# A change to a kernel

A Trainium2 kernel in Tile for eight cores. Each change is traced through the code before it is run; then its result is given, and at the end why.

## The inputs

From the reference program:

~~~python
D_MODEL = 1024
BATCH = 1
SEQ = 2048
DEPTH = 1
N_MIXERS = 4
N_HEADS = 16
HEAD_DIM = D_MODEL // N_HEADS
D_FF = ((8 * D_MODEL // 3 + 127) // 128) * 128
SHORT_CONV_K = 3
CONFORMER_K = 31
FFN_CONV_K = 3
FOX_Q_BLOCK = 128
MOBA_BLOCK = 256
MOBA_TOPK = 3
MOBA_Q_CHUNK = 64
ALIBI_MAX_EXP = 8.0
RMS_EPS = 1e-6
LN_EPS = 1e-5
NEG_INF = -1e30
kernel_name = 'hybrid_interleaved_conv_fox_moba_block'
_drawn_inputs = setup_float32
def setup_float32(seed: int = 0) -> dict:
    key = jax.random.key(0)
    ks = iter(jax.random.split(key, 40))
    f32 = jnp.float32
    D = D_MODEL
    def w(shape, fan_in, mult=1.0):
        return jax.random.normal(next(ks), shape, f32) * (mult * fan_in ** -0.5)
    def gain(shape):
        return 1.0 + 0.02 * jax.random.normal(next(ks), shape, f32)
    def bias(shape):
        return 0.02 * jax.random.normal(next(ks), shape, f32)
    n_a, n_b, n_c, n_d = [len(range(m, DEPTH, N_MIXERS)) for m in range(N_MIXERS)]
    return {
        'x': jax.random.normal(next(ks), (BATCH, SEQ, D), f32),
        'c': jax.random.normal(next(ks), (BATCH, D), f32),
        'ln_mix_g': gain((DEPTH, D)),
        'ln_ffn_g': gain((DEPTH, D)),
        'ada_w': w((DEPTH, D, 6 * D), D, 0.5),
        'ada_b': bias((DEPTH, 6 * D)),
        'ffn_up': w((DEPTH, D, 2 * D_FF), D),
        'ffn_conv': w((DEPTH, FFN_CONV_K, D_FF), FFN_CONV_K),
        'ffn_down': w((DEPTH, D_FF, D), D_FF),
        'sc_in': w((n_a, D, 3 * D), D),
        'sc_conv': w((n_a, SHORT_CONV_K, D), SHORT_CONV_K),
        'sc_out': w((n_a, D, D), D),
        'cf_in': w((n_b, D, 2 * D), D),
        'cf_dw': w((n_b, CONFORMER_K, D), CONFORMER_K),
        'cf_dw_b': bias((n_b, D)),
        'cf_ln_g': gain((n_b, D)),
        'cf_ln_b': bias((n_b, D)),
        'cf_out': w((n_b, D, D), D),
        'fox_in': w((n_c, D, 3 * D + N_HEADS), D),
        'fox_bf': jax.random.uniform(next(ks), (n_c, N_HEADS), f32, 1.0, 4.0),
        'fox_qn': gain((n_c, HEAD_DIM)),
        'fox_kn': gain((n_c, HEAD_DIM)),
        'fox_out': w((n_c, D, D), D),
        'moba_in': w((n_d, D, 3 * D), D),
        'moba_qn': gain((n_d, HEAD_DIM)),
        'moba_kn': gain((n_d, HEAD_DIM)),
        'moba_out': w((n_d, D, D), D),
    }
def setup_float32(seed=0):
    import zlib
    import numpy as np
    out = dict(_drawn_inputs(seed))
    spreads = {}
    factors = {'ln_mix_g': 4.511, 'ln_ffn_g': 39.138}
    for name, (base, spread) in spreads.items():
        noise = np.random.default_rng([zlib.crc32(name.encode()), seed]).standard_normal(out[name].shape)
        drawn = base * np.exp(spread * noise) if base else spread * noise
        out[name] = jnp.asarray(drawn.astype(out[name].dtype))
    for name, factor in factors.items():
        out[name] = (out[name] * factor).astype(out[name].dtype)
    return out
def setup_inputs():
    return {k: jnp.asarray(v).astype(jnp.bfloat16) for k, v in setup_float32(0).items()}
~~~

## The kernel

This version passes the check below.

~~~python
import concourse.bass as bass
import concourse.tile as tile
from concourse import mybir
from concourse.libnrt import PhysicalAddress
from concourse.masks import make_identity
from concourse.replica_groups import get_dma_mask_from_physical, logical_to_physical_core_id
BF = mybir.dt.bfloat16
F32 = mybir.dt.float32
ACT = mybir.ActivationFunctionType
ALU = mybir.AluOpType
D = 1024
DFF = 2816
NJ = DFF // 128
RMS_EPS = 1e-6
GROUPS = [list(range(8))]
PIECES = ((0, 0, 512), (0, 512, 512), (1, 0, 256), (1, 256, 256), (1, 512, 256), (1, 768, 128), (1, 896, 128))
def input_shard_spec():
    return {}
def kernel(tc, ins, outs):
    nc = tc.nc
    x = ins["x"][0]
    out = outs[0][0]
    with (
        tc.sbuf_pool(name="cst", bufs=1) as cst,
        tc.sbuf_pool(name="wk", bufs=1) as wk,
        tc.sbuf_pool(name="tmp", bufs=3) as tmp,
        tc.sbuf_pool(name="wpool", bufs=1) as wp,
        tc.psum_pool(name="psum", bufs=8) as pp,
        tc.manual_schedule(engines={mybir.EngineType.PE, mybir.EngineType.SP}),
    ):
        def psum(dt=F32):
            return pp.tile([128, 512 if dt == F32 else 1024], dt, name="ps", tag="ps")
        def after(load, inst):
            tc.add_manual_dep(
                load.ins, inst.ins.name,
                mybir.DependencyInfo(mybir.DependencyClass.Sync, mybir.DependencyReason.DATA),
                reason="order",
            )
        def to_all(cc, sem, dst, src):
            for arm in tc.SwitchCoreId([mybir.EngineType.Pool], n=128):
                rank = arm.logical % 8
                me = logical_to_physical_core_id(arm.logical)
                peers = [logical_to_physical_core_id(arm.logical - rank + r) for r in range(8)]
                masks = [get_dma_mask_from_physical(me, p) if p != me else 0xFFFF for p in peers]
                free, engines = set(range(16)), {}
                for p, m in sorted(zip(peers, masks), key=lambda pm: bin(pm[1]).count("1")):
                    pick = sorted(e for e in free if m >> e & 1)[:2]
                    free -= set(pick)
                    engines[p] = sum(1 << e for e in pick)
                send = []
                for p in peers:
                    to = PhysicalAddress.from_phys(p)
                    send.append(
                        bass.RemoteDMATransfer(
                            dma_engine_mask=engines[p], src=src,
                            dst=bass.Dst(dst(rank), rid=to.rid, pnc=to.pnc, write_sem=sem.sem),
                        )
                    )
                cc.remote_dma_fused(send)
        c_sb = cst.tile([128, 8], BF, name="c_sb")
        ada1 = cst.tile([128, 8, 256], BF, name="ada1")
        xin = [wk.tile([128, D], BF, name=f"x{t}", tag="e2k", bufs=4) for t in range(2)]
        xh = wk.tile([32, 128], BF, name="xh")
        rows = cst.tile([98, 128], BF, name="rows")
        b1 = cst.tile([2, 128], BF, name="b1")
        b2 = cst.tile([4, 128], BF, name="b2")
        lnm = cst.tile([8, 128], BF, name="lnm")
        ada_w = ins["ada_w"][0].rearrange("(p j) n -> p j n", j=8)
        sc_in = ins["sc_in"][0].rearrange("(k p) n -> p k n", p=128)
        off = {"b": 0, "c": D, "x": 2 * D}
        win = {}
        def load_in(typ, half, q=None, ks=(0, 8)):
            if (typ, half) not in win:
                win[typ, half] = wp.tile([128, 8, 512], BF, name="wbig", tag="wbig", bufs=6)
            o, n = (0, 512) if q is None else (q * 256, 256)
            c0 = off[typ] + half * 512 + o
            k0, k1 = ks
            return nc.sync.dma_start(
                out=win[typ, half][:, k0:k1, o : o + n], in_=sc_in[:, k0:k1, c0 : c0 + n]
            )
        for arm in tc.SwitchCoreId([mybir.EngineType.SP], n=128):
            rank = arm.logical % 8
            r0, c0 = rank * 256, rank * 256
            h0 = (r0 + 2044) % 2048
            nc.sync.dma_start(out=xin[1][:], in_=x[r0 + 128 : r0 + 256, :])
            nc.sync.dma_start(out=c_sb[:], in_=ins["c"][0].rearrange("(p j) -> p j", j=8))
            nc.sync.dma_start(out=xin[0][:], in_=x[r0 : r0 + 128, :])
            nc.sync.dma_start(out=xh[:], in_=x[h0 : h0 + 4, :].rearrange("t (k p) -> (t k) p", p=128))
            nc.sync.dma_start(out=ada1[:, 0:6], in_=ada_w[:, 0:6, c0 : c0 + 256])
            nc.sync.dma_start(out=b1[:], in_=ins["ada_b"][0][c0 : c0 + 256].rearrange("(r c) -> r c", c=128))
            nc.sync.dma_start(out=ada1[:, 6:8], in_=ada_w[:, 6:8, c0 : c0 + 256])
            nc.sync.dma_start(out=lnm[:], in_=ins["ln_mix_g"][0].rearrange("(k p) -> k p", p=128))
            load_in("c", 0, 0)
        pid = nc.vector.partition_id()
        m1 = cst.tile([128, 16], F32, name="m1")
        m2 = cst.tile([32, 128], BF, name="m2")
        xT = wk.tile([128, 8, 272], BF, name="xT")[:, :, 12:272]
        hT = wk.tile([128, 8, 272], BF, name="hT")[:, :, 12:272]
        with tc.collective(replica_groups=GROUPS, shared_outs=[m1[:], m2[:]], sems=2) as cc:
            with tc.manual_schedule(
                engines={mybir.EngineType.DVE, mybir.EngineType.Activation, mybir.EngineType.Pool}
            ):
                warm = cst.tile([128, 256], BF, name="warm")
                nc.vector.memset(warm[:], 0.0)
                ident = cst.tile([128, 128], BF, name="ident")
                make_identity(nc, ident[:])
                identf = cst.tile([128, 128], F32, name="identf")
                ones = cst.tile([128, 128], BF, name="ones")
                nc.vector.memset(ones[:], 1.0 / D)
                mhalf = cst.tile([128, 4], F32, name="mhalf")
                nc.vector.memset(mhalf[:], -0.5)
                maskt = cst.tile([128, 8], F32, name="maskt")
                nc.vector.memset(maskt[:], 1.0)
                nc.vector.memset(maskt[:, 0:1], 0.0)
                mask = cst.tile([128, 1], F32, name="mask")
                nc.vector.tensor_copy(identf[:], ident[:])
                nc.vector.tensor_copy(mask[:], maskt[:, bass.ds(pid, 1)])
                cs = cst.tile([128, 8], BF, name="cs")
                nc.scalar.activation(cs[:], warm[:, 0:8], ACT.Silu)
                ps_w, misc = psum(), psum()
                ps_n = [psum() for _ in range(4)]
                def squares(t, n):
                    junk = tmp.tile([128, 768], BF, name="junk", tag="f4")
                    junk2 = tmp.tile([128, 512], BF, name="junk2", tag="ta")
                    ma = wk.tile([128, 1], F32, name=f"ma{t}")
                    mb = wk.tile([128, 1], F32, name=f"mb{t}")
                    nc.scalar.activation(junk[:, 0:n], xin[t][:, 0:n], ACT.Square, scale=1.0 / 32.0, accum_out=ma[:])
                    nc.vector.scalar_tensor_tensor(
                        junk2[:, 0 : 1024 - n], xin[t][:, n:1024], 1.0 / D, xin[t][:, n:1024], ALU.mult, ALU.mult,
                        accum_out=mb[:],
                    )
                    return ma, mb
                def inv_rms(ma, mb, name):
                    ms = wk.tile([128, 1], F32, name=f"ms_{name}")
                    nc.vector.scalar_tensor_tensor(ms[:], ma[:], RMS_EPS, mb[:], ALU.add, ALU.add)
                    r = wk.tile([128, 1], F32, name=f"r_{name}")
                    nc.gpsimd.tensor_tensor(r[:], ms[:], mhalf[:, 0:1], ALU.pow)
                    return r
                def diag(r, eng=nc.vector):
                    n = r.shape[0]
                    dg = wk.tile([n, n], BF, name=f"dg_{r.name}")
                    made = eng.tensor_scalar(dg[:], ident[0:n, 0:n], r[:], None, ALU.mult)
                    return dg, made
                def raw(t, ps, ks=range(8)):
                    for k in ks:
                        nc.tensor.transpose(
                            ps[:, k * 128 : k * 128 + 128], xin[t][:, k * 128 : (k + 1) * 128], ident[:]
                        )
                def raw_out(t, ps):
                    nc.scalar.activation(
                        xT[:, :, 4 + t * 128 : 132 + t * 128], ps[:].rearrange("p (k t) -> p k t", k=8), ACT.Copy
                    )
                def normed_at(t, k):
                    if k == 0:
                        return ps_w[:, 256 + 128 * t : 384 + 128 * t]
                    at = 256 * (k % 4 // 2) + 128 * t
                    return ps_n[2 * (k // 4) + k % 2][:, at : at + 128]
                def normed(t, dg, ks=range(8)):
                    for k in ks:
                        nc.tensor.matmul(
                            normed_at(t, k),
                            lhsT=xin[t][:, k * 128 : (k + 1) * 128], rhs=dg[:], start=True, stop=True,
                        )
                def halo(c0, rhs):
                    nc.tensor.matmul(misc[:, c0 : c0 + 32], lhsT=xh[:], rhs=rhs, start=True, stop=True)
                    return misc[:, c0 : c0 + 32].rearrange("p (t k) -> p k t", k=8)
                four = wk.tile([32, 4], F32, name="four")
                nc.vector.tensor_reduce(
                    four[:], identf[0:32, 0:32].rearrange("p (t k) -> p t k", k=8), mybir.AxisListType.X, ALU.add
                )
                same = wk.tile([32, 32], F32, name="same")
                nc.vector.tensor_copy(
                    same[:].rearrange("p (t k) -> p t k", k=8), four[:].unsqueeze(2).to_broadcast([32, 4, 8])
                )
                ps_x = [psum(BF), psum(BF)]
                def matvec(js):
                    for h in range(2):
                        for j in js:
                            mv = nc.tensor.matmul(
                                ps_n[3][:, 32 * h : 32 * h + 32], lhsT=ada1[:, j, h * 128 : h * 128 + 128],
                                rhs=cs[:, j : j + 1].to_broadcast([128, 32]),
                                start=False, stop=j == 7, skip_group_check=True,
                            )
                    return mv
                raw(1, ps_x[1])
                sq1 = squares(1, 570)
                nc.scalar.activation(cs[:], c_sb[:], ACT.Silu)
                r1 = inv_rms(*sq1, "1")
                raw(0, ps_x[0], range(6))
                xhT = halo(0, ident[0:32, 0:32])
                sqh = wk.tile([32, 1], F32, name="sqh")
                junkh = wk.tile([32, 128], BF, name="junkh")
                nc.vector.scalar_tensor_tensor(junkh[:], xh[:], 1.0 / D, xh[:], ALU.mult, ALU.mult, accum_out=sqh[:])
                nc.tensor.matmul(ps_n[1][0:32, 0:1], lhsT=same[:], rhs=sqh[:], start=True, stop=True)
                r0 = inv_rms(*squares(0, 600), "0")
                msh = wk.tile([32, 1], F32, name="msh")
                nc.vector.tensor_scalar(msh[:], ps_n[1][0:32, 0:1], RMS_EPS, None, ALU.add)
                nc.scalar.activation(xT[:, :, 0:4], xhT, ACT.Copy)
                rh = wk.tile([32, 1], F32, name="rh")
                nc.gpsimd.tensor_tensor(rh[:], msh[:], mhalf[0:32, 0:1], ALU.pow)
                dg1, _ = diag(r1)
                nc.tensor.matmul(
                    ps_n[3][:, 0:64].rearrange("p (h n) -> p h n", h=2), lhsT=b1[:],
                    rhs=ident[0:2, 0:2].unsqueeze(2).to_broadcast([2, 2, 32]), start=True, stop=False, skip_group_check=True
                )
                m1_soon = matvec(range(6))
                matvec(range(6, 8))
                m1c = cst.tile([128, 2], F32, name="m1c")
                m1_ready = nc.vector.tensor_copy(m1c[:], ps_n[3][:, 0:64].rearrange("p (h n) -> p h n", h=2)[:, :, 0])
                to_all(cc, cc.sems[0], lambda r: m1[:, 2 * r : 2 * r + 2], m1c[:])
                cc.wait_inc(cc.sems[0], 16, acquire=[m1[:]])
                dg0, _ = diag(r0)
                nc.tensor.matmul(misc[:, 96:104], lhsT=lnm[:], rhs=ident[0:8, 0:8], start=True, stop=True)
                gm = cst.tile([128, 8], F32, name="gm")
                nc.vector.tensor_copy(gm[:], misc[:, 96:104])
                dgh, _ = diag(rh)
                normed(1, dg1, (0, 1, 3))
                normed(0, dg0, (0, 1, 3))
                normed(1, dg1, (2,))
                xnhp = halo(32, dgh[:])
                xnh = wk.tile([128, 8, 4], F32, name="xnh")
                nc.scalar.activation(xnh[:], xnhp, ACT.Copy, scale=mask[:])
                normed(1, dg1, (5, 7, 4, 6))
                normed(0, dg0, (2, 5, 7, 4, 6))
                gs1 = cst.tile([128, 8], F32, name="gs1")
                sh1 = m1
                nc.vector.scalar_tensor_tensor(gs1[:], m1[:, 8:16], 1.0, gm[:], ALU.add, ALU.mult)
                sh1m = wk.tile([128, 8], F32, name="sh1m")
                nc.vector.tensor_scalar(sh1m[:], sh1[:, 0:8], mask[:], None, ALU.mult)
                def modulated(k):
                    at = 256 * (k % 4 // 2)
                    src = ps_w[:, 256:512] if k == 0 else ps_n[2 * (k // 4) + k % 2][:, at : at + 256]
                    dst = hT[:, k, 4:260]
                    if k % 2 == 0:
                        nc.vector.tensor_scalar(dst, src, gs1[:, k : k + 1], sh1[:, k : k + 1], ALU.mult, ALU.add)
                    else:
                        nc.scalar.activation(
                            dst, src, ACT.Identity, bias=sh1[:, k : k + 1], scale=gs1[:, k : k + 1]
                        )
                hh = wk.tile([128, 8, 4], F32, name="hh")
                nc.gpsimd.tensor_tensor(hh[:], xnh[:], gs1[:].unsqueeze(2).to_broadcast([128, 8, 4]), ALU.mult)
                nc.gpsimd.tensor_tensor(
                    hT[:, :, 0:4], hh[:], sh1m[:].unsqueeze(2).to_broadcast([128, 8, 4]), ALU.add
                )
                for k in range(8):
                    modulated(k)
                raw_out(1, ps_x[1])
                ident_d = cst.tile([128, 128], BF, name="ident_d")
                nc.vector.tensor_scalar(ident_d[:], ident[:], float(D), None, ALU.mult)
            nc.sync.dma_start(out=rows[0:24], in_=ins["sc_conv"][0].rearrange("t (k p) -> (t k) p", p=128))
            nc.sync.dma_start(out=rows[24:32], in_=ins["ln_ffn_g"][0].rearrange("(k p) -> k p", p=128))
            nc.sync.dma_start(out=rows[32:98], in_=ins["ffn_conv"][0].rearrange("t (k p) -> (t k) p", p=128))
            after(load_in("x", 0, 0, (0, 4)), m1_soon)
            load_in("x", 0, 0, (4, 8))
            load_in("c", 0, 1)
            load_in("x", 0, 1)
            ada2 = wp.tile([128, 8, 512], BF, name="ada2", tag="L8", bufs=4, padded_shape=[128, 8, 528])
            for q in range(2):
                load_in("c", 1, q)
                for ks in ((0, 4), (4, 8)):
                    load_in("x", 1, q, ks)
            pid_sp = nc.sync.partition_id()
            nc.sync.dma_start(
                out=b2[:],
                in_=ins["ada_b"][0][bass.ds(pid_sp * 512 + 2048, 512)].rearrange("(r c) -> r c", c=128),
            )
            nc.sync.dma_start(
                out=ada2[:],
                in_=ada_w[:, :, bass.ds(pid_sp * 512 + 2048, 512)],
            )
            load_in("b", 0)
            for q in range(2):
                load_in("b", 1, q)
            up = ins["ffn_up"][0].rearrange("(k p) n -> p k n", p=128)
            down = ins["ffn_down"][0].rearrange("(k p) n -> p k n", p=128)
            wu = {}
            wd = []
            def load_ffn(qs):
                for q in qs:
                    for typ, o in (("u", 0), ("g", DFF)):
                        w = wp.tile([128, 8, 256], BF, name="wup", tag="wup", bufs=11)
                        nc.sync.dma_start(out=w[:], in_=up[:, :, o + q * 256 : o + q * 256 + 256])
                        wu[typ, q] = w
                    for i in {4: (0,), 5: (1,), 6: (2,), 9: (3,), 10: (4, 5)}.get(q, ()):
                        n = min(4, NJ - 4 * i)
                        w = wp.tile([128, 4, D], BF, name="wbig", tag="wbig", bufs=6)
                        nc.sync.dma_start(out=w[:, :n], in_=down[:, 4 * i : 4 * i + n, :])
                        wd.append(w)
            def mm_in(ps, typ, j, k, a=0, b=260):
                nc.tensor.matmul(
                    ps[:, 0 : b - a], lhsT=win[typ, j // 4][:, k, (j % 4) * 128 : (j % 4) * 128 + 128],
                    rhs=hT[:, k, a:b], start=k == 0, stop=k == 7,
                )
            cv = wp.tile([128, 8, 264], F32, name="cv", tag="L8", bufs=4)[:, :, 0:258]
            def conv_mix(j, pc, px):
                cx = tmp.tile([128, 260], BF, name="cx")
                nc.scalar.activation(cx[:], pc[:, 0:260], ACT.Copy)
                p = tmp.tile([128, 260], F32, name="p", tag="ta")
                nc.vector.tensor_tensor(p[:], px[:, 0:260], cx[:], ALU.mult)
                t1 = tmp.tile([128, 258], F32, name="t1", tag="tb")
                nc.scalar.activation(t1[:], p[:, 2:260], ACT.Copy, scale=cols[:, 16 + j : 17 + j])
                t2 = tmp.tile([128, 258], F32, name="t2", tag="tc")
                nc.vector.scalar_tensor_tensor(t2[:], p[:, 1:259], cols[:, 8 + j : 9 + j], t1[:], ALU.mult, ALU.add)
                nc.vector.scalar_tensor_tensor(cv[:, j, :], p[:, 0:258], cols[:, j : j + 1], t2[:], ALU.mult, ALU.add)
            cols = cst.tile([128, 98], F32, name="cols")
            grp = {("c", j): psum() for j in (0, 1)}
            def first_in(typ, ks):
                for k in ks:
                    for j in (0, 1):
                        mm_in(grp[typ, j], typ, j, k)
            first_in("c", (0, 1))
            raw(0, ps_x[0], range(6, 8))
            raw_out(0, ps_x[0])
            first_in("c", (2,))
            grp.update({("x", j): psum() for j in (0, 1)})
            first_in("x", (0, 1))
            for k in range(3, 8):
                first_in("c", (k,))
                first_in("x", (k - 1,))
            first_in("x", (7,))
            ps_r = psum()
            nc.tensor.matmul(ps_r[:, 0:98], lhsT=rows[:], rhs=ident[0:98, 0:98], start=True, stop=True)
            nc.vector.tensor_copy(cols[:], ps_r[:, 0:98])
            for j in (0, 1):
                conv_mix(j, grp["c", j], grp["x", j])
            for j in range(2, 8):
                pc, px = psum(), psum()
                for k in range(8):
                    mm_in(pc, "c", j, k)
                if j == 7:
                    ps_m2 = psum()
                    for b in range(4):
                        for i in range(8):
                            nc.tensor.matmul(
                                ps_m2[:, b : b + 1], lhsT=ada2[:, i, b * 128 : b * 128 + 128], rhs=cs[:, i : i + 1],
                                start=i == 0, stop=i == 7,
                            )
                    m2c = cst.tile([128, 4], BF, name="m2c")
                    nc.vector.tensor_copy(m2c[:], ps_m2[:, 0:4])
                for k in range(8):
                    mm_in(px, "x", j, k)
                conv_mix(j, pc, px)
                if j == 7:
                    ps_t2 = psum(BF)
                    nc.tensor.transpose(ps_t2[0:4, 0:128], m2c[:], ident[:])
                    m2s = cst.tile([4, 128], BF, name="m2s")
                    m2_ready = nc.vector.tensor_tensor(m2s[:], ps_t2[0:4, 0:128], b2[:], ALU.add)
                    to_all(cc, cc.sems[1], lambda r: m2[4 * r : 4 * r + 4, :], m2s[:])
                    cc.wait_inc(cc.sems[1], 16, acquire=[m2[:]])
                    wout = []
                    sc_out = ins["sc_out"][0].rearrange("(k p) n -> p k n", p=128)
                    for half in range(2):
                        w = wp.tile([128, 8, 512], BF, name=f"wout{half}", tag="L8", bufs=4)
                        for o in (0, 256):
                            c0 = half * 512 + o
                            ld = nc.sync.dma_start(out=w[:, :, o : o + 256], in_=sc_out[:, :, c0 : c0 + 256])
                            if c0 == 256:
                                after(ld, m2_ready)
                        wout.append(w)
                    load_ffn(range(8))
        gat = wk.tile([128, 8, 272], BF, name="gat")[:, :, 14:272]
        spans = ((0, 130), (130, 258))
        def b_block(h, j):
            a, b = spans[h]
            pb = psum()
            for k in range(8):
                mm_in(pb, "b", j, k, a + 2, b + 2)
            return nc.vector.tensor_tensor(gat[:, j, a:b], pb[:, 0 : b - a], cv[:, j, a:b], ALU.mult)
        for j in range(8):
            b_block(0, j)
        for j in range(2):
            b_block(1, j)
        ps_c2 = psum(BF)
        nc.tensor.transpose(ps_c2[:, 0:32], m2[:], ident[0:32, 0:32])
        mod2 = cst.tile([128, 32], F32, name="mod2")
        nc.vector.tensor_copy(mod2[:], ps_c2[:, 0:32])
        gs2 = cst.tile([128, 8], F32, name="gs2")
        nc.vector.scalar_tensor_tensor(gs2[:], mod2[:, 16:24], 1.0, cols[:, 24:32], ALU.add, ALU.mult)
        sh2 = mod2[:, 8:16]
        row2 = nc.dram_tensor("row2", [8, 128], BF)
        nc.gpsimd.dma_start(out=row2[:], in_=m2[24:32, :])
        gt1 = mod2[:, 0:8]
        x1T = wk.tile([128, 8, 272], BF, name="x1T")[:, :, 14:272]
        h2T = wk.tile([128, 8, 272], BF, name="h2T")[:, :, 14:272]
        sqs = [wk.tile([128, 8, 130], BF, name=f"sq{h}") for h in range(2)]
        part = [wk.tile([128, 2, 130], F32, name=f"part{h}") for h in range(2)]
        def out_proj(h, j):
            a, b = spans[h]
            py = psum()
            for k in range(8):
                nc.tensor.matmul(
                    py[:, 0 : b - a], lhsT=wout[j // 4][:, k, (j % 4) * 128 : (j % 4) * 128 + 128],
                    rhs=gat[:, k, a:b], start=k == 0, stop=k == 7,
                )
            nc.vector.scalar_tensor_tensor(
                x1T[:, j, a:b], py[:, 0 : b - a], gt1[:, j : j + 1], xT[:, j, 2 + a : 2 + b], ALU.mult, ALU.add
            )
            nc.scalar.activation(sqs[h][:, j, 0 : b - a], x1T[:, j, a:b], ACT.Square)
            n = b - a
            if j == 3:
                nc.gpsimd.tensor_tensor(
                    part[h][:, :, 0:n], sqs[h][:, 0:2, 0:n], sqs[h][:, 2:4, 0:n], ALU.add
                )
            if j == 5:
                nc.gpsimd.tensor_tensor(
                    sqs[h][:, 4:6, 0:n], part[h][:, :, 0:n], sqs[h][:, 4:6, 0:n], ALU.add
                )
        sh2m = cst.tile([128, 8], F32, name="sh2m")
        nc.vector.tensor_scalar(sh2m[:], sh2, mask[:], None, ALU.mult)
        def spread_diag(r, h):
            diag = wk.tile([128, 128], BF, name=f"diag{h}")
            (nc.gpsimd if h else nc.vector).tensor_scalar(diag[:], ident_d[:], r[:], None, ALU.mult)
            return diag
        def ssq(h):
            s0 = 2 if h == 0 else 0
            ps = psum()
            for j in range(4, 8):
                nc.tensor.matmul(ps[:, 0:1], lhsT=sqs[h][:, j, s0 : s0 + 128], rhs=ones[:, 0:1], start=j == 4, stop=j == 7)
            if h == 0:
                nc.tensor.matmul(ps[:, 8:16], lhsT=ones[:], rhs=sqs[0][:, 4:8, 0:2], start=True, stop=True)
            ms = wk.tile([128, 1], F32, name=f"n_ms{h}")
            r = wk.tile([128, 1], F32, name=f"n_r{h}")
            nc.vector.tensor_scalar(ms[:], ps[:, 0:1], RMS_EPS, None, ALU.add)
            nc.gpsimd.tensor_tensor(r[:], ms[:], mhalf[:, 0:1], ALU.pow)
            if h == 1:
                return r
            diag = spread_diag(r, 0)
            if h == 0:
                mb = wk.tile([128, 2], F32, name="n_mb")
                nc.vector.tensor_reduce(
                    mb[:], ps[:, 8:16].rearrange("p (k t) -> p t k", k=4), mybir.AxisListType.X, ALU.add
                )
                mbe = wk.tile([128, 2], F32, name="n_mbe")
                nc.vector.tensor_scalar(mbe[:], mb[:], RMS_EPS, None, ALU.add)
                rb = wk.tile([128, 2], F32, name="rb")
                nc.gpsimd.tensor_tensor(rb[:], mbe[:], mhalf[:, 0:2], ALU.pow)
            return diag, rb
        def spread(diag, h):
            ps = psum()
            nc.tensor.matmul(ps[:, 0:128], lhsT=ones[:], rhs=diag[:], start=True, stop=True)
            bs = wk.tile([128, 128], F32, name=f"bs{h}")
            nc.scalar.activation(bs[:], ps[:, 0:128], ACT.Copy)
            return ps, bs
        def before(r):
            u = wk.tile([128, 8, 2], F32, name="u")
            first = nc.vector.tensor_tensor(
                u[:], x1T[:, :, 0:2], r[:].unsqueeze(1).to_broadcast([128, 8, 2]), ALU.mult
            )
            after(first, last_gat)
            v = wk.tile([128, 8, 2], F32, name="v")
            nc.vector.scalar_tensor_tensor(
                v[:], u[:], mask[:], gs2[:].unsqueeze(2).to_broadcast([128, 8, 2]), ALU.mult, ALU.mult
            )
            nc.vector.tensor_tensor(
                h2T[:, :, 0:2], v[:], sh2m[:].unsqueeze(2).to_broadcast([128, 8, 2]), ALU.add
            )
        def modulate(h, k, bc):
            a, b = (2, 130) if h == 0 else spans[1]
            on_pool = k in ((5, 7) if h == 0 else (1, 3, 5, 7))
            t = tmp.tile([128, 128], F32, name="hp" if on_pool else "hn", bufs=3)
            if on_pool:
                nc.gpsimd.tensor_tensor(t[:], x1T[:, k, a:b], bc[1][:], ALU.mult)
                if h == 0:
                    nc.scalar.activation(
                        h2T[:, k, a:b], t[:], ACT.Identity, bias=sh2[:, k : k + 1], scale=gs2[:, k : k + 1]
                    )
                else:
                    nc.gpsimd.tensor_scalar(
                        h2T[:, k, a:b], t[:], gs2[:, k : k + 1], sh2[:, k : k + 1], ALU.mult, ALU.add
                    )
            else:
                nc.vector.scalar_tensor_tensor(
                    t[:], x1T[:, k, a:b], gs2[:, k : k + 1], bc[0][:, 0:128], ALU.mult, ALU.mult
                )
                nc.scalar.activation(h2T[:, k, a:b], t[:], ACT.Identity, bias=sh2[:, k : k + 1])
        res = wk.tile([128, 2, D], BF, name="res")
        def x1_nat(k):
            nc.sync.dma_start_transpose(out=res[:, :, k * 128 : k * 128 + 128], in_=x1T[:, k, 2:258])
        act = [wk.tile([128, 256], BF, name=f"act{j}") for j in range(NJ)]
        def mm_u(pu, j, k, a, n):
            q, o = j // 2, (j % 2) * 128
            nc.tensor.matmul(
                pu[:, 0 : n + 2], lhsT=wu["u", q][:, k, o : o + 128], rhs=h2T[:, k, a : a + n + 2],
                start=k == 0, stop=k == 7,
            )
        def mm_g(pg, j, k, a, n):
            q, o = j // 2, (j % 2) * 128
            nc.tensor.matmul(
                pg[:, 0:n], lhsT=wu["g", q][:, k, o : o + 128], rhs=h2T[:, k, a + 2 : a + n + 2],
                start=k == 0, stop=k == 7,
            )
        def glu(j, a, n, pu, pg):
            w = [cols[:, 32 + 22 * i + j : 33 + 22 * i + j] for i in range(3)]
            t1 = tmp.tile([128, 256], F32, name="f1", tag="ta")
            nc.scalar.activation(t1[:, :n], pu[:, 2 : n + 2], ACT.Copy, scale=w[2])
            t2 = tmp.tile([128, 256], F32, name="f2", tag="tb")
            nc.vector.scalar_tensor_tensor(t2[:, :n], pu[:, 1 : n + 1], w[1], t1[:, :n], ALU.mult, ALU.add)
            t3 = tmp.tile([128, 256], F32, name="f3", tag="tc")
            last = nc.vector.scalar_tensor_tensor(t3[:, :n], pu[:, 0:n], w[0], t2[:, :n], ALU.mult, ALU.add)
            s = tmp.tile([128, 256], F32, name="f4", tag="f4")
            nc.scalar.activation(s[:, :n], t3[:, :n], ACT.Silu)
            nc.vector.tensor_tensor(act[j][:, a : a + n], pg[:, 0:n], s[:, :n], ALU.mult)
            return last
        def ffn(j, a, n, aside=None):
            pu, pg = psum(), psum()
            for k in range(8):
                mm_u(pu, j, k, a, n)
            if aside:
                aside()
            for k in range(8):
                mm_g(pg, j, k, a, n)
            glu(j, a, n, pu, pg)
        def ffn_pair(j0, a, n, aside=None):
            ps = [(psum(), psum()) for _ in range(2)]
            for k in range(8):
                if aside and k == 6:
                    aside()
                for i in range(2):
                    mm_u(ps[i][0], j0 + i, k, a, n)
                    mm_g(ps[i][1], j0 + i, k, a, n)
            return [glu(j0 + i, a, n, *ps[i]) for i in range(2)]
        SPLIT = 8
        for j in range(8):
            out_proj(0, j)
        for j in range(2, 4):
            b_block(1, j)
        with tc.high_priority():
            diag_a, rb = ssq(0)
        for j in range(4, 8):
            last_gat = b_block(1, j)
        bc_a = spread(diag_a, 0)
        for j in range(8):
            out_proj(1, j)
            if j == 0:
                before(rb)
            modulate(0, j, bc_a)
        half_b = []
        def ssq_b():
            with tc.high_priority():
                half_b.append(ssq(1))
        for k in range(8):
            x1_nat(k)
        load_ffn(range(8, NJ // 2))
        gt2 = wk.tile([128, D], BF, name="gt2", tag="e2k", bufs=4)
        ld = nc.gpsimd.dma_start(out=gt2[:], in_=row2[:].rearrange("r c -> (r c)").unsqueeze(0).to_broadcast([128, D]))
        after(ld, last_gat)
        ffn_pair(0, 0, 128, ssq_b)
        ffn(2, 0, 128)
        bc_b = []
        diag_b = spread_diag(half_b[0], 1)
        def spread_b():
            with tc.high_priority():
                bc_b.extend(spread(diag_b, 1))
        for j in range(3, SPLIT):
            ffn(j, 0, 128)
            if j == 3:
                spread_b()
            for k in {3: (1, 3, 5, 7, 0, 2), 4: (4, 6)}.get(j, ()):
                modulate(1, k, bc_b)
        for j in range(2):
            ffn(j, 128, 128)
        for j in range(2, SPLIT):
            ffn(j, 128, 128)
        for j in range(SPLIT, NJ):
            ffn(j, 0, 256)
        land = [wp.tile([128, 7 * 512], BF, name=f"land{b}", tag="L8", bufs=4) for b in range(4)]
        nc.vector.tensor_copy(land[0][:, 0:1], act[18][:, 255:256])
        with tc.collective(replica_groups=GROUPS, shared_outs=[b[:] for b in land], sems=len(PIECES) - 1) as cc:
            last = PIECES[-1]
            tail = [wp.tile([128, 16, 128], BF, name="wup", tag="wup", bufs=11) for _ in range(2)]
            for i, w in enumerate(wd):
                n = min(4, NJ - 4 * i)
                nc.gpsimd.tensor_tensor(
                    tail[i // 4][:, (i % 4) * 4 : (i % 4) * 4 + n, :], w[:, 0:n, 896:1024],
                    gt2[:, 896:1024].unsqueeze(1).to_broadcast([128, n, 128]), ALU.mult,
                )
            for t, c0, n in PIECES:
                ps = psum()
                if (t, c0, n) == last:
                    nc.tensor.matmul(ps[:, :n], lhsT=x1T[:, 7, 130:258], rhs=ident[:], start=True, stop=False)
                    for j in range(NJ):
                        nc.tensor.matmul(
                            ps[:, :n], lhsT=act[j][:, 128:256], rhs=tail[j // 16][:, j % 16, :],
                            start=False, stop=j == NJ - 1,
                        )
                    nc.vector.tensor_copy(res[:, t, c0 : c0 + n], ps[:, :n])
                    continue
                for j in range(NJ):
                    nc.tensor.matmul(
                        ps[:, :n], lhsT=act[j][:, t * 128 : t * 128 + 128],
                        rhs=wd[j // 4][:, j % 4, c0 : c0 + n], start=j == 0, stop=j == NJ - 1,
                    )
                for i in range(0, n, 256):
                    m, c = min(n, 256), c0 + i
                    o = tmp.tile([128, 256], F32, name="o", tag="ta")
                    nc.vector.tensor_tensor(
                        o[:, :m], ps[:, i : i + m], gt2[:, c : c + m], ALU.mult
                    )
                    nc.vector.tensor_tensor(res[:, t, c : c + m], o[:, :m], res[:, t, c : c + m], ALU.add)
            def sem_of(i):
                return min(i, len(PIECES) - 2)
            def landing(i):
                t, c0, n = PIECES[i]
                if n == 128:
                    return whole(t, 768, 256)[:, :, c0 - 768 : c0 - 640]
                return whole(t, c0, n)
            def whole(t, c0, n):
                at = 7 * (c0 % 512)
                return land[2 * t + c0 // 512][:, at : at + 7 * n].rearrange("p (r n) -> p r n", r=7)
            out_r = out.rearrange("(r t p) f -> t p r f", t=2, p=128)
            for arm in tc.SwitchCoreId([mybir.EngineType.Pool, mybir.EngineType.SP, mybir.EngineType.Activation], n=128):
                rank = arm.logical % 8
                root = logical_to_physical_core_id(arm.logical - rank)
                if rank == 0:
                    cc.wait_entry_barrier(synchronizes=[b[:] for b in land])
                    total = sum(
                        bin(get_dma_mask_from_physical(logical_to_physical_core_id(arm.logical + r), root)).count("1")
                        for r in range(1, 8)
                    )
                    for i, sem in enumerate(cc.sems):
                        parts = [p for p in range(len(PIECES)) if sem_of(p) == i]
                        cc.wait_inc(sem, total * len(parts), acquire=[landing(p) for p in parts])
                    for t, c0, n in PIECES[:-2] + ((1, 768, 256),):
                        nc.scalar.dma_start(out=out_r[t][:, 0, c0 : c0 + n], in_=res[:, t, c0 : c0 + n])
                        nc.sync.dma_start(out=out_r[t][:, 1:8, c0 : c0 + n], in_=whole(t, c0, n))
                else:
                    me = logical_to_physical_core_id(arm.logical)
                    to = PhysicalAddress.from_phys(root)
                    for i, (t, c0, n) in enumerate(PIECES):
                        cc.remote_dma(
                            landing(i)[:, rank - 1, :], res[:, t, c0 : c0 + n], remote_sem=cc.sems[sem_of(i)],
                            pid=to.pnc, routing_id=to.rid, dma_engine_mask=get_dma_mask_from_physical(me, root),
                        )
~~~

## The check

Each version is built for the chip and then run in the instruction-level simulator with its race detector on. The run must end, and the outputs must be finite and agree with the reference within bounds. A version can fail by a data race, a semaphore race, a deadlock, NaN or inf, wrong values, a read of memory that it has not written, or a refusal by the build. The simulator fills memory that was never written with NaN and refuses most reads of bytes that still belong to an earlier tile. Tile gives a tile its slot at its first write; tiles of one tag take their slots in the order in which the code first writes them, while other ready work may be reordered; a deadlock over slots is found when the kernel is built.

## Change 1, to the kernel above

~~~diff
--- before.py
+++ after.py
@@ -82,15 +82,15 @@
             rank = arm.logical % 8
             r0, c0 = rank * 256, rank * 256
             h0 = (r0 + 2044) % 2048
+            nc.sync.dma_start(out=xh[:], in_=x[h0 : h0 + 4, :].rearrange("t (k p) -> (t k) p", p=128))
             nc.sync.dma_start(out=xin[1][:], in_=x[r0 + 128 : r0 + 256, :])
             nc.sync.dma_start(out=c_sb[:], in_=ins["c"][0].rearrange("(p j) -> p j", j=8))
+            nc.sync.dma_start(out=ada1[:, 0:4], in_=ada_w[:, 0:4, c0 : c0 + 256])
+            nc.sync.dma_start(out=b1[:], in_=ins["ada_b"][0][c0 : c0 + 256].rearrange("(r c) -> r c", c=128))
+            nc.sync.dma_start(out=ada1[:, 4:8], in_=ada_w[:, 4:8, c0 : c0 + 256])
             nc.sync.dma_start(out=xin[0][:], in_=x[r0 : r0 + 128, :])
-            nc.sync.dma_start(out=xh[:], in_=x[h0 : h0 + 4, :].rearrange("t (k p) -> (t k) p", p=128))
-            nc.sync.dma_start(out=ada1[:, 0:6], in_=ada_w[:, 0:6, c0 : c0 + 256])
-            nc.sync.dma_start(out=b1[:], in_=ins["ada_b"][0][c0 : c0 + 256].rearrange("(r c) -> r c", c=128))
-            nc.sync.dma_start(out=ada1[:, 6:8], in_=ada_w[:, 6:8, c0 : c0 + 256])
             nc.sync.dma_start(out=lnm[:], in_=ins["ln_mix_g"][0].rearrange("(k p) -> k p", p=128))
-            load_in("c", 0, 0)
+            load_in("c", 0, 0, (0, 5))
         pid = nc.vector.partition_id()
         m1 = cst.tile([128, 16], F32, name="m1")
         m2 = cst.tile([32, 128], BF, name="m2")
@@ -182,51 +182,50 @@
                                 start=False, stop=j == 7, skip_group_check=True,
                             )
                     return mv
-                raw(1, ps_x[1])
-                sq1 = squares(1, 570)
-                nc.scalar.activation(cs[:], c_sb[:], ACT.Silu)
-                r1 = inv_rms(*sq1, "1")
-                raw(0, ps_x[0], range(6))
-                xhT = halo(0, ident[0:32, 0:32])
                 sqh = wk.tile([32, 1], F32, name="sqh")
                 junkh = wk.tile([32, 128], BF, name="junkh")
                 nc.vector.scalar_tensor_tensor(junkh[:], xh[:], 1.0 / D, xh[:], ALU.mult, ALU.mult, accum_out=sqh[:])
                 nc.tensor.matmul(ps_n[1][0:32, 0:1], lhsT=same[:], rhs=sqh[:], start=True, stop=True)
-                r0 = inv_rms(*squares(0, 600), "0")
+                xhT = halo(0, ident[0:32, 0:32])
+                raw(1, ps_x[1])
+                sq1 = squares(1, 570)
                 msh = wk.tile([32, 1], F32, name="msh")
                 nc.vector.tensor_scalar(msh[:], ps_n[1][0:32, 0:1], RMS_EPS, None, ALU.add)
-                nc.scalar.activation(xT[:, :, 0:4], xhT, ACT.Copy)
                 rh = wk.tile([32, 1], F32, name="rh")
                 nc.gpsimd.tensor_tensor(rh[:], msh[:], mhalf[0:32, 0:1], ALU.pow)
-                dg1, _ = diag(r1)
+                nc.scalar.activation(cs[:], c_sb[:], ACT.Silu)
+                r1 = inv_rms(*sq1, "1")
+                dgh, _ = diag(rh)
                 nc.tensor.matmul(
                     ps_n[3][:, 0:64].rearrange("p (h n) -> p h n", h=2), lhsT=b1[:],
                     rhs=ident[0:2, 0:2].unsqueeze(2).to_broadcast([2, 2, 32]), start=True, stop=False, skip_group_check=True
                 )
-                m1_soon = matvec(range(6))
-                matvec(range(6, 8))
+                matvec(range(4))
+                xnhp = halo(32, dgh[:])
+                m1_soon = matvec(range(4, 8))
+                dg1, _ = diag(r1)
                 m1c = cst.tile([128, 2], F32, name="m1c")
-                m1_ready = nc.vector.tensor_copy(m1c[:], ps_n[3][:, 0:64].rearrange("p (h n) -> p h n", h=2)[:, :, 0])
+                nc.vector.tensor_copy(m1c[:], ps_n[3][:, 0:64].rearrange("p (h n) -> p h n", h=2)[:, :, 0])
                 to_all(cc, cc.sems[0], lambda r: m1[:, 2 * r : 2 * r + 2], m1c[:])
+                nc.scalar.activation(xT[:, :, 0:4], xhT, ACT.Copy)
+                xnh = wk.tile([128, 8, 4], F32, name="xnh")
+                nc.scalar.activation(xnh[:], xnhp, ACT.Copy, scale=mask[:])
+                normed(1, dg1, (0, 1, 3, 2))
+                r0 = inv_rms(*squares(0, 600), "0")
+                raw(0, ps_x[0], range(4))
+                nc.tensor.matmul(misc[:, 96:104], lhsT=lnm[:], rhs=ident[0:8, 0:8], start=True, stop=True)
+                normed(1, dg1, (5, 7, 4, 6))
                 cc.wait_inc(cc.sems[0], 16, acquire=[m1[:]])
-                dg0, _ = diag(r0)
-                nc.tensor.matmul(misc[:, 96:104], lhsT=lnm[:], rhs=ident[0:8, 0:8], start=True, stop=True)
                 gm = cst.tile([128, 8], F32, name="gm")
                 nc.vector.tensor_copy(gm[:], misc[:, 96:104])
-                dgh, _ = diag(rh)
-                normed(1, dg1, (0, 1, 3))
-                normed(0, dg0, (0, 1, 3))
-                normed(1, dg1, (2,))
-                xnhp = halo(32, dgh[:])
-                xnh = wk.tile([128, 8, 4], F32, name="xnh")
-                nc.scalar.activation(xnh[:], xnhp, ACT.Copy, scale=mask[:])
-                normed(1, dg1, (5, 7, 4, 6))
-                normed(0, dg0, (2, 5, 7, 4, 6))
+                raw(0, ps_x[0], range(4, 6))
                 gs1 = cst.tile([128, 8], F32, name="gs1")
                 sh1 = m1
                 nc.vector.scalar_tensor_tensor(gs1[:], m1[:, 8:16], 1.0, gm[:], ALU.add, ALU.mult)
                 sh1m = wk.tile([128, 8], F32, name="sh1m")
                 nc.vector.tensor_scalar(sh1m[:], sh1[:, 0:8], mask[:], None, ALU.mult)
+                dg0, _ = diag(r0)
+                normed(0, dg0, (0, 1, 3, 2, 5, 7, 4, 6))
                 def modulated(k):
                     at = 256 * (k % 4 // 2)
                     src = ps_w[:, 256:512] if k == 0 else ps_n[2 * (k // 4) + k % 2][:, at : at + 256]
~~~

### Trace

1. The diff, hunk by hunk.
   - SP loads: `xh` moves first and `xin[0]` moves after `ada1`. The `ada1` split moves from 6/2 to 4/4.
   - SP loads, last line: `load_in("c", 0, 0)` becomes `load_in("c", 0, 0, (0, 5))`. This touches `win["c", 0]`, tag `wbig`, rows k of columns 0:256.
   - Prologue: the halo statistics (`sqh`, `same` matmul into `ps_n[1]`, `misc` 0:32) move ahead of `raw(1)`. `dgh` and `xnhp` (`misc` 32:64) move up between the two `matvec` calls, which are now `range(4)` and `range(4, 8)`.
   - `m1_soon` is now the return of `matvec(range(4, 8))`, and the name `m1_ready` disappears.
   - `normed(1, ...)`, `squares(0, 600)` and `raw(0)` move around `to_all` and `wait_inc`. `dg0` and `normed(0, ...)` move after `sh1m`. `gm` stays after the wait.

2. `ada1` coverage: the writes are `ada1[:, 0:4]` and `ada1[:, 4:8]`, and `matvec(range(4))` reads j = 0..3 while `matvec(range(4, 8))` reads j = 4..7. All eight planes are written before the reads that depend on them, so the split closes there.

3. Does the bias matmul still open the group in `ps_n[3][:, 0:64]`? It is issued with `start=True, stop=False` before `matvec(range(4))`, and every `matvec` matmul has `start=False`. Between the two calls comes `halo(32, dgh[:])`, which writes `misc`. Each `psum()` tile takes a 2 KiB bank, so `misc` and `ps_n[3]` are different banks. The Trainium skill's PSUM page limits a `first_mm` clear to the bank written, so the halo leaves these bits alone.

4. Does `normed(1, dg1, ...)` damage the sums before `m1c` reads them? For k = 5, `normed_at` gives `ps_n[2*1+1]` = `ps_n[3]`, columns 128:256. For k = 7 it gives columns 384:512. These are issued after the last `matvec`, so the group no longer needs its bits, and clearing bits leaves data. The `m1c` copy is also written earlier in the code than `normed(1, dg1, (5, 7, 4, 6))`, and same-bank accesses of PE and DVE are serialised by Tile. `normed(0)` at k = 5 overwrites columns 0:128 later still.

5. `ps_n[1]`: the `same` matmul writes `[0:32, 0:1]`, and `msh` reads it. `normed(1)` at k = 1 writes 128:256 and `normed(0)` at k = 1 writes 0:128, both after `msh` in the code. The tracked dependency holds them back.

6. Producers of the moved reads.
   - `junkh` reads `xh`, now the first load.
   - `dgh` needs `rh`, written by the Pool `pow` on `msh`, two statements above it.
   - `dg1` needs `r1`, which precedes it.
   - `xnh` needs `mask`, set before.
   - `dg0` needs `r0`, made from `squares(0, 600)` above.
   - `gm` needs `misc[:, 96:104]`, and the `lnm` matmul stands above it.
   - `m1_ready` has no other reader in the printed code; the later `after` uses `m2_ready`.

7. Can the engine orders lock? SP issues every prologue load without waiting on PE, and only then waits for `m1_soon` through `after(load_in("x", 0, 0, (0, 4)), m1_soon)`. PE reaches that matmul after `xhT`, `raw(1)` and the `dgh` halo. The halo needs Pool's `rh`, which needs DVE's `msh`, which needs the earlier `same` matmul. Pool runs `rh`, `r1`, the send, `r0`, then the wait. The send needs `m1c`, which needs `matvec(range(4, 8))`; nothing in that chain needs `r0` or the received `m1`. No cycle appears.

8. `raw(0)`: the trips are `range(4)`, `range(4, 6)` and, unchanged, `range(6, 8)` before `raw_out(0, ps_x[0])`. Together these are k = 0..7, each once, so `xT` is complete. The `normed` lists (0,1,3,2) plus (5,7,4,6) cover eight k for t = 1, and the single t = 0 list covers eight too.

9. Who loads k = 5..7 of the `c` weights, columns 0:256? With `ks=(0, 5)` and q = 0, `load_in` gives o = 0, n = 256 and writes `win["c", 0][:, 0:5, 0:256]`. The remaining calls for this tile: `load_in("c", 0, 1)` has q = 1, o = 256, and writes `[:, 0:8, 256:512]`. The calls `load_in("c", 1, q)` use another tile, `win["c", 1]`. No line writes `win["c", 0][:, 5:8, 0:256]`; the second hunk adds no `load_in`, and the SP code after it is unchanged.

10. Who reads those bytes? `first_in("c", (k,))` for k in range(3, 8) calls `mm_in(grp["c", j], "c", j, k)` with j = 0 and 1. There `lhsT=win["c", 0][:, k, j*128 : j*128+128]`. First trip k = 3: written. Middle trip k = 5, j = 0: `[:, 5, 0:128]`, not written. Last trip k = 7, j = 1: `[:, 7, 128:256]`, not written. That is six matmuls on 128-column weights.

11. Might the slot hold older data? Tag `wbig` has `bufs=6`, and the six `win` tiles come first in code order, with `win["c", 0]` first of all; the `wd` tiles come later. So the bytes are fresh, filled with NaN. On use they would enter `grp["c", 0]` and `grp["c", 1]`, then `cx`, `p` and `cv`, on every core.

12. Weighing: the PSUM reordering, the split of `ada1`, and the engine orders all close. The missing k = 5..7 load is certain on every schedule. It is met first as a read of memory never written, with NaN only as its consequence. The forecast is a failure by an unwritten read at `first_in("c", (5,))`.

Verdict before the run: it reads memory that it has not written, or goes out of bounds (chance of passing: 3 in 100).

### Result

The version read memory that it had not written, or went out of bounds.

~~~text
concourse.bass_interp.WorkerFailure: Worker process crashed during simulation: 1 (exit code 1), 2 (exit code 1), 3 (exit code 1), 4 (exit code 1), 5 (exit code 1), 6 (exit code 1), 7 (exit code 1), 8 (exit code 1)
Worker 1 raised RuntimeError: Attempt to read data for sbuf tensor wbig_129 (id: 15) accessed memory that's uninitialized
(The other workers' errors are in this exception's `raised`, and on stderr.)
~~~

## Trying a fix

Step 9 found this fault. The message's `wbig_129` fits `win["c", 0]`, whose planes 5:8 in columns 0:256 no load fills; the crash on workers 1 to 8 matches a rank-independent omission. A repair has to supply those planes; after the `m1_soon` wait keeps the load deferred.

~~~diff
--- before.py
+++ after.py
@@ -251,4 +251,5 @@
             nc.sync.dma_start(out=rows[32:98], in_=ins["ffn_conv"][0].rearrange("t (k p) -> (t k) p", p=128))
             after(load_in("x", 0, 0, (0, 4)), m1_soon)
+            load_in("c", 0, 0, (5, 8))
             load_in("x", 0, 0, (4, 8))
             load_in("c", 0, 1)
~~~

Planes 0:5 and 5:8 now cover all eight of columns 0:256, and the new write stands before `first_in`, so Tile makes the matmuls wait for it. It uses the existing tile and adds no slot or bytes. SP waits for `m1_soon`, whose chain needs no later load. The remaining risk is a second fault in the reordered prologue that the crash hid, but its PSUM uses and engine orders recount cleanly. Chance of passing: 92 in 100.

The patched version passed the check.

The run confirms that `load_in("c", 0, 0, (5, 8))` closes the gap; the patched version was not run on a chip. It cures the fault with the writer that was missing and keeps the reordered prologue. It adds no `after` of its own: on SP's queue it stands behind the load that waits for `m1_soon`. That gives up an earlier start for planes 5 to 7. Another place to mend is the prologue load itself, restored to `load_in("c", 0, 0)`, which would take back the deferral. "Recount cleanly" for the PSUM uses and engine orders rests on reading; the pass found no second fault but tested no hunk alone.

## Why change 1 failed

Each byte that a matmul reads needs a writer, and a tile whose bytes nothing has written before holds only the simulator's NaN fill there; the rule comes from the code and the check's terms. Before the change the default `ks=(0, 8)` in `load_in` protected these reads, by filling all eight planes of columns 0:256 in one call. A chip would be harmed too, by the code: the contraction would use whatever SBUF held for 3 of 8 planes (not run).

The trace in hindsight. The forecast was right; steps 9 to 11 decided it. Three steps contain false words.

Step 1: "`dgh` and `xnhp` (`misc` 32:64) move up between the two `matvec` calls". Only `xnhp` stands between them; `dgh` is made before the bias matmul, and so before `matvec(range(4))`. Nothing later rests on this.

Step 6: "two statements above it". The `pow` that writes `rh` is the third statement above `dgh`, after which come the `cs` activation and `r1`; the order claimed still holds.

Step 7: "Pool runs `rh`, `r1`, the send, `r0`, then the wait". By default `cc.wait_inc` executes nothing and holds no engine. Later accesses of the acquired `m1`, such as those that make `gs1` and `sh1m`, wait for the count of 16. Its finding of no cycle stands, since nothing the send needs reads the received `m1`.

The patched version passed with the reordered prologue in place, so the run showed no fault in what steps 2 to 8 closed.

To carry over. When a load is cut down to a range of planes, list all loads of that tile by plane and column, and check that together they cover every slice the matmul loop reads; a split that drops its second part leaves unwritten weights.
